# A change to a kernel

A Trainium2 kernel in raw Bass. Each change is traced through the code before it is run; then its result is given, and at the end why.

## The inputs

From the reference program:

~~~python
D_MODEL = 1024
BATCH = 1
SEQ = 256
DEPTH = 2
CTX_LEN = 256
GRID_W = 64
N_BRANCH = 3
BRANCH_W = D_MODEL // 2
RET_HEADS = 4
RET_DK = BRANCH_W // RET_HEADS
DIFF_HEADS = 4
DIFF_DV = BRANCH_W // DIFF_HEADS
DIFF_DQK = DIFF_DV // 2
MLP_GROUPS = 4
MLP_GW = BRANCH_W // MLP_GROUPS
CHUNK = 128
RET_CHUNK = 128
Q_BLOCK = 128
ROPE_BASE = 10000.0
EPS = 1e-6
KV_SIZES = (BRANCH_W, BRANCH_W, BRANCH_W, BRANCH_W)
REST_SIZES = (BRANCH_W,) * 7 + (N_BRANCH * D_MODEL,)
IN_SIZES = KV_SIZES + REST_SIZES
KV_COLS = 4 * BRANCH_W
IN_COLS = KV_COLS + 7 * BRANCH_W + N_BRANCH * D_MODEL
HEAD_DIM = 64
SB_HEADS = 8
FOX_HEADS = 8
DSA_HEADS = 8
DSA_KV_HEADS = 2
DSA_GROUP = DSA_HEADS // DSA_KV_HEADS
IDX_HEADS = 4
IDX_DIM = 64
BRANCH_WIDTH = SB_HEADS * HEAD_DIM
D_FF = 4 * D_MODEL
ROPE_THETA = 500000.0
ROT_DIM = HEAD_DIM // 4
TOPK_MAX = 256
NORM_EPS = 1e-6
COL_TOTAL = sum(COL_SIZES)
COL_SPLITS = tuple(sum(COL_SIZES[:i + 1]) for i in range(len(COL_SIZES) - 1))
def setup_inputs(seed=0):
    out = dict(first_inputs(seed))
    for name, value in second_inputs(seed + 1).items():
        if name != "x":
            out[name + "_2"] = value
    return out
def setup_inputs(seed=0):
    import zlib
    import numpy as np
    out = dict(_drawn_inputs(seed))
    spreads = {}
    factors = {'diff_lambda_k': 4.013, 'g_mix_2': 2.68, 'g_final_2': 2.712}
    for name, (base, spread) in spreads.items():
        noise = np.random.default_rng([zlib.crc32(name.encode()), seed]).standard_normal(out[name].shape)
        drawn = base * np.exp(spread * noise) if base else spread * noise
        out[name] = jnp.asarray(drawn.astype(out[name].dtype))
    for name, factor in factors.items():
        out[name] = (out[name] * factor).astype(out[name].dtype)
    return out
~~~

## The kernel

This version passes the check below. Parts that the changes do not touch are left out, as marked.

~~~python
import math
from contextlib import ExitStack, contextmanager
import numpy as np
import concourse.bass as bass
from concourse import mybir
F32, F32R, BF16, I32 = mybir.dt.float32, mybir.dt.float32r, mybir.dt.bfloat16, mybir.dt.int32
ACT, ALU, AX = mybir.ActivationFunctionType, mybir.AluOpType, mybir.AxisListType
P = 128
D = 1024
S = 256
TT = S // P
KT = D // P
# ... lines 13 to 16 left out
DEPTH = 2
W = 512
EPS = 1e-6
NEG = -1e30
# ... lines 21 to 25 left out
ROT = DH // 8
# ... lines 27 to 37 left out
    def __call__(self, sem, n=1):
# ... lines 39 to 53 left out
def constants():
# ... lines 55 to 57 left out
    def angles(dim):
        n = dim // 4
        inv = (np.float32(10000.0) ** (-np.arange(n, dtype=np.float32) / np.float32(n))).astype(np.float32)
        ang = np.concatenate([rows[:, None] * inv, cols[:, None] * inv], axis=-1)
        both = np.stack([np.cos(ang), np.sin(ang)], axis=1).astype(np.float32)
# ... lines 63 to 85 left out
    half = np.stack([np.eye(P), np.where(p[None, :] > p[:, None], NEG, 0),
                     np.where(p[:, None] >= p[None, :], NEG, 0)], axis=1).astype(np.float32)
    return parts, dist.reshape(P, -1), head.reshape(P, -1), half.reshape(P, -1)
def packs(inp, parts, half):
# ... lines 90 to 96 left out
    stage = [half, spread(inp["diff_lambda_q"]), spread(inp["diff_lambda_k"])]
    return dict(cond=cond, small=np.concatenate(small, axis=1), stage=np.concatenate(stage, axis=1),
                const=np.concatenate(list(parts.values()), axis=1), pos=by_part(inp["positions_2"][0]))
def build(nc, g, out):
# ... lines 101 to 110 left out
    with ExitStack() as ctx:
        def sem(name):
            return ctx.enter_context(nc.semaphore(name))
# ... lines 114 to 136 left out
        stage = sb_at("stage", [P, 3 * P + 8 * DH], F32, place["rtmp"])
        dq = stage[:, 3 * P:3 * P + 4 * DH].rearrange("p (a n) -> p a n", a=4)
        dk = stage[:, 3 * P + 4 * DH:].rearrange("p (a n) -> p a n", a=4)
# ... lines 140 to 181 left out
        half = sb("half", [P, 3, P], BF16)
        ident, later, every, upto = cst["ident"], cst["later"], cst["every"], cst["upto"]
        ident16, causal16, strict16 = half[:, 0], half[:, 1], half[:, 2]
# ... lines 185 to 192 left out
        modG = sb("modG", [P, DEPTH, KT, 2])
        n_small = DEPTH * (24 + 8 + 8 + 4 + 8 + 8 + 8 + NF)
        small = sb("small", [P, n_small])
        sm_at = np.cumsum([0, DEPTH * 24, DEPTH * 8, DEPTH * 8, DEPTH * 4, DEPTH * 8, DEPTH * 8, DEPTH * 8]).tolist()
        bmodT = small[:, sm_at[0]:sm_at[1]].rearrange("p (l k) -> p l k", l=DEPTH)
        gpreT = small[:, sm_at[1]:sm_at[2]].rearrange("p (l k) -> p l k", l=DEPTH)
        gpostT = small[:, sm_at[2]:sm_at[3]].rearrange("p (l k) -> p l k", l=DEPTH)
        bs = small[:, sm_at[3]:sm_at[4]].rearrange("p (l a) -> p l a", l=DEPTH)
        gT = small[:, sm_at[4]:sm_at[6]].rearrange("p (a l k) -> p a l k", a=2, l=DEPTH)
        logits = small[:, sm_at[6]:sm_at[7]]
        bfg = small[:, sm_at[7]:].rearrange("p (l n) -> p l n", l=DEPTH)
# ... lines 204 to 208 left out
        lgt = sb("lgt", [P, 6, DEPTH * 8])
        lg = sb("lg", [P, DEPTH, 2, H1])
        reachv = sb("reachv", [P, 4, 2, H1])
        lam = sb("lam", [P, 4])
        nlam = sb("nlam", [P, DEPTH])
        nmx = sb("nmx", [P, 4, 2])
        sums = sb("sums", [P, 2, 2])
        rsum = sb("rsum", [P, 2, 2])
        bst = sb("bst", [P, TT, 6])
        bag = sb("bag", [P, TT, 2])
        dev = sb("dev", [P, TT])
        gate2 = [sb_at(f"gate2_{n}", [P, TT, CH], F32, at) for n, at in enumerate((
            zb + 33792, zb + 37888, tb + 25600, place["cx"], place["cx"] + 4096))] + [gate2_5]
        assert TT * GL * 4 <= 33792
        posi = sb("posi", [P, TT], I32)
        ang = sb("ang", [P, 4, TT, ROT])
        rope_2 = sb("rope_2", [P, TT, 2, ROT])
        fg = sb("fg", [P, 3, TT, NF])
        wis = sb("wis", [P, TT, NI])
        mx8 = sb("mx8", [P, TT, 8])
        hsum = sb("hsum", [P, 2, TT, 2])
        hrec = sb("hrec", [P, 2, TT, 2])
        assert place["at"] <= nc.sbuf_usable_end, (place["at"], nc.sbuf_usable_end)
        g_banks = ctx.enter_context(nc.psum_tensor("G", [P, 4, CH], F32))
        a_banks = ctx.enter_context(nc.psum_tensor("A", [P, 4, CH], F32))
        G = [g_banks[:, i] for i in range(4)]
        A = [a_banks[:, i] for i in range(4)]
        HB = [A[2], A[3], G[2], G[3]]
        HB_EDGE = [A[2], A[3], A[2], A[3]]
        HB_OUT = [A[0], A[1], A[2], A[3]]
        HB_DOWN = [A[0], A[1], A[2], G[2]]
        PAIR = [a_banks[:, 0:2], g_banks[:, 2:4]]
        OUT = [A[2], A[3]]
# ... lines 242 to 248 stand in the diff
        mod_used, mod_copied = sem("mod_used"), sem("mod_copied")
        gate_ready = sem("gate_ready")
        gate_copied, squared = sem("gate_copied"), sem("squared")
        raw_full = [sem(f"raw_full{i}") for i in range(SLOTS)]
        hi_ready, lo_ready, weights_used = sem("hi_ready"), sem("lo_ready"), sem("weights_used")
        eps_set = sem("eps_set")
        act_step, dve_step = sem("act_step"), sem("dve_step")
        silu_c = sem("silu_c")
        lg_exp, lg_ready, lam_dot, lam_exp = sem("lg_exp"), sem("lg_ready"), sem("lam_dot"), sem("lam_exp")
        ang_ready, sin_ready = sem("ang_ready"), sem("sin_ready")
        projected, evacuated, out_projected, out_evacuated = (sem(n) for n in (
            "projected", "evacuated", "out_projected", "out_evacuated"))
        mod_turned, modT_ready = sem("mod_turned"), sem("modT_ready")
        ws_turned, wsT_ready = sem("ws_turned"), sem("wsT_ready")
        decay_exp, decay_built, reach_ready = (sem(n) for n in (
            "decay_exp", "decay_built", "reach_ready"))
        rms_ready, norm_ready, h_turned, h_high, h_split = (sem(n) for n in (
            "rms_ready", "norm_ready", "h_turned", "h_high", "h_split"))
        rstd_ready = sem("rstd_ready")
        ss_ready, x_updated, x_closed = sem("ss_ready"), sem("x_updated"), sem("x_closed")
        var_ready, dev_ready, topk_step = sem("var_ready"), sem("dev_ready"), sem("topk_step")
        rope_in, rope_done = sem("rope_in"), sem("rope_done")
        roped, turned, turned_copied = sem("roped"), sem("turned"), sem("turned_copied")
        state_v, state_sum, state_copied = sem("state_v"), sem("state_sum"), sem("state_copied")
        ret_scores, ret_weights, ret_cross, cross_read, ret_out, ret_read = (sem(n) for n in (
            "ret_scores", "ret_weights", "ret_cross", "cross_read", "ret_out", "ret_read"))
        diff_scores, diff_max, diff_exp, diff_mixed, diff_turned, diff_aT, diff_out, diff_read = (sem(n) for n in (
            "diff_scores", "diff_max", "diff_exp", "diff_mixed", "diff_turned", "diff_aT", "diff_out", "diff_read"))
        mlp_vn, mlp_mixed = sem("mlp_vn"), sem("mlp_mixed")
        branches_ready = sem("branches_ready")
        late_projected, late_evacuated, gates_ready = sem("late_projected"), sem("late_evacuated"), sem("gates_ready")
        split_turned, split_hi, split_lo = sem("split_turned"), sem("split_hi"), sem("split_lo")
        branch_out, merged, gate_spread = sem("branch_out"), sem("merged"), sem("gate_spread")
        idx_dots, idx_relu, idx_summed, selected = (sem(n) for n in ("idx_dots", "idx_relu", "idx_summed", "selected"))
        forget_in, forget_exp, forget_log, forget_ready, cum_out, cum_copied = (sem(n) for n in (
            "forget_in", "forget_exp", "forget_log", "forget_ready", "cum_out", "cum_copied"))
        sb_scores, sb_log, sb_soft, sb_cum, sb_weights = (sem(n) for n in (
            "sb_scores", "sb_log", "sb_soft", "sb_cum", "sb_weights"))
        sm_scores, sm_max, sm_exp, sm_turned, sm_copied = (sem(n) for n in (
            "sm_scores", "sm_max", "sm_exp", "sm_turned", "sm_copied"))
        sm_normed, heads_out = sem("sm_normed"), sem("heads_out")
# ... lines 290 to 296 stand in the diff
        assert slabs % SLOTS == 0
        assert TOPK == 8 * H2
        NARROW = (GL - FL - CH) // 2
        assert FL + CH + 2 * NARROW == GL and NARROW % 2 == 0
        FIRST = [(FL, CH), (FL + CH, NARROW), (FL + CH + NARROW, NARROW)]
        LATE = [MV, RG, DG, MU, MG]
        GATE_HOMES = [RK, RQ, DKc, DQ, RV, DV]
        Y_HOMES = [RG, DG]
        LATE_SLABS = (len(LATE) + len(GATE_HOMES)) * SLOTS
        STEPS = 3 * PAIRS
        LATE_FIRST = 7 * SLOTS - 2 * STEPS
        block = ctx.enter_context(nc.Block())
        @block.sync
        def _(sp):
            w = Tally(sp)
            def slab(mat, row, col, slot, n=CH):
                sp.wait_ge(lo_ready, w(lo_ready))
                src = mat[bass.ds(row, SLAB_K * P), bass.ds(col, n)].rearrange("(k p) n -> p k n", p=P)
                sp.dma_start(raw[:, slot, :, 0:n], src).then_inc(raw_full[slot], 16)
            def chunk(mat, row, col, n=CH):
                for s in range(SLOTS):
                    slab(mat, row + s * SLAB_K * P, col, s, n)
            flat = {k: g[k].rearrange("l r n -> (l r) n") for k in (
                "w_mod", "w_in", "w_out", "w_in_2", "w_out_2", "w_up_2", "w_down_2")}
            flat |= {k: g[k].rearrange("l b r n -> (l b r) n") for k in ("w_branch_out", "w_branch_2")}
            mods = {"n": 0}
            def mod_slab():
# ... lines 324 to 365 left out
            for l in range(DEPTH):
# ... lines 367 to 390 left out
        def _(pool):
            w = Tally(pool)
            pool.memset(wlo[:].bitcast(F32), 0.0).then_inc(lo_ready, SLOTS)
            def low_chunk(n):
                for s in range(SLOTS):
                    pool.wait_ge(hi_ready, w(hi_ready))
                    pool.tensor_tensor(wlo[:, s, :, 0:n], raw[:, s, :, 0:n], whi[:, s, :, 0:n].bitcast(F32), ALU.subtract)\
# ... lines 398 to 401 left out
            low_chunks((slabs - DEPTH * LAYER_SLABS) // SLOTS + 1)
            for l in range(DEPTH):
                low_chunk(NARROW)
                low_chunk(NARROW)
                low_chunks(LAYER_SLABS // SLOTS - 2 - (1 if l == DEPTH - 1 else 0))
        @block.scalar
        def _(act):
            w = Tally(act)
            def link(ins):
                ins.then_inc(act_step, 1)
                act.wait_ge(act_step, w(act_step))
# ... lines 413 to 519 left out
                                split(2 * n + 1)
                    return
                edge()
                for n in range(D // CH):
                    act.wait_ge(weights_used, w(weights_used))
                    split(2 * n)
                    for t in range(TT):
                        act.wait_ge(projected, w(projected))
                        act.activation(oproj[:, t, n * CH:(n + 1) * CH], G[2 * n + t][:], ACT.Copy).then_inc(out_evacuated, 1)
                    split(2 * n + 1)
            act.dma_start(cx[:], g["ctx"][0].rearrange("(t p) d -> p t d", p=P)).then_inc(ctx_in, 16)
            act.dma_start(const[:, 0:N_FIRST], g["p_const"][:, 0:N_FIRST]).then_inc(ident_in, 16)
            act.dma_start(small[:], g["p_small"]).then_inc(params_in, 16)
            act.wait_ge(eps_set, w(eps_set, 3))
            act.wait_ge(cond_in, w(cond_in, 16))
            act.activation(cond[:, :, 0:2], cT[:], ACT.Silu).then_inc(silu_c, 1)
            def tables(l):
                at = 0
                for part in dist_parts[l]:
                    n = part.shape[1] * TT * S
                    act.dma_start(part[:].rearrange("p a n -> p (a n)"), g["k_dist"][:, at:at + n]).then_inc(tables_in, 16)
                    at += n
                act.dma_start(wsins[l][:], g["mlp_w_s"][l].rearrange("a i j -> i a j")).then_inc(tables_in, 16)
            def mod_copy(bank, dst):
                act.wait_ge(mod_used, w(mod_used, SLOTS))
                act.activation(dst, bank[:, 0:MODN], ACT.Copy).then_inc(mod_copied, 1)
            def setup_rest():
# ... lines 547 to 553 stand in the diff
                    norm(cx)
                    for c in range(4):
                        mod_copy((A[0], A[1], G[0], G[1])[c], modrow[:, c])
                    split(0)
                    split(1)
                    act.wait_ge(modT_ready, w(modT_ready))
                stream_high(n, range(4) if n == 0 else (2, 3))
                if n == 0:
# ... lines 562 to 571 stand in the diff
                    for h in heads:
                        if h >= 2:
                            act.wait_ge(decay_built, w(decay_built))
                        act.activation(e[:, h % 2, 0], dists[l][0], ACT.Exp, scale=lg[:, l, 0, h:h + 1])
                        act.activation(e[:, h % 2, 1], dists[l][1], ACT.Exp, scale=lg[:, l, 1, h:h + 1]).then_inc(decay_exp, 1)
                if is_x:
                    pass_by(0)
                else:
                    evacuate(0, columns(z, RK), ACT.Copy)
                if n == 0:
                    mod_copy(A[2], moddrop[:, 0])
                    setup_rest()
                def reach(l):
                    for a in range(4):
                        for d in range(2):
                            ins = act.activation(reachv[:, a, d], lg[:, l, d], ACT.Exp,
                                                 scale=cst["reach"][:, 2 * a + d:2 * a + d + 1])
                    ins.then_inc(reach_ready, 1)
                heads_dst = [((cdkT[:] if a == 2 and not is_x else tT[:, a])[:, 2 * b:2 * b + 2], DH ** -0.5 if a == 3 else 1.0)
                             for a in range(4) for b in range(2)]
                def copy_heads(g):
                    act.wait_ge(turned, w(turned))
                    dst, scale = heads_dst[g]
                    act.activation(dst.rearrange("p h s -> p (h s)"), A[g % 2][:], ACT.Copy, scale=scale).then_inc(turned_copied, 1)
                def beside_rv(s):
                    copy_heads(s)
                def beside_dv(s):
# ... lines 599 to 605 left out
                        act.activation(cdkT[:, 2 * s - 2:2 * s].rearrange("p h s -> p (h s)"), A[2 - s][:], ACT.Copy)\
                           .then_inc(turned_copied, 1)
                        stream_high(3, (s - 1,))
                ctx_values = [cdv[:, t] for t in range(TT)]
                def copy_ws():
                    act.wait_ge(ws_turned, w(ws_turned))
                    act.activation(wsT[:].rearrange("p a i -> p (a i)"), A[0][:], ACT.Copy).then_inc(wsT_ready, 1)
                if is_x:
                    pass_by(1)
                else:
                    evacuate(1, columns(z, RQ if full else RV), ACT.Copy)
                if n == 0:
                    mod_copy(A[3], moddrop[:, 1])
                    copy_ws()
                    act.wait_ge(lg_ready, w(lg_ready))
                    act.wait_ge(tables_in, w(tables_in, 16 * N_TABLE[l]))
                    decays((0, 1), l)
                if n == 1:
                    act.wait_ge(x_updated, w(x_updated))
                def copy_states():
                    for h in range(H1):
                        act.wait_ge(state_sum, w(state_sum))
                        act.activation(state[:, h].rearrange("p d n -> p (d n)"), A[h % 4][:, 0:2 * DK1], ACT.Copy,
                                       scale=DK1 ** -0.5).then_inc(state_copied, 1)
                if is_x:
                    pass_by(0)
                else:
# ... lines 633 to 644 stand in the diff
                    act.wait_ge(x_updated, w(x_updated))
                    norm(x)
                    copy_states()
                    decays((2, 3), l)
                if is_x:
                    pass_by(1)
                else:
# ... lines 652 to 657 stand in the diff
                    evacuate(0, columns(z, RV), ACT.Copy, beside=beside_rv)
                    if n == 0:
                        mod_copy(A[2], modkept[2])
# ... lines 661 to 666 stand in the diff
                if not full:
                    continue
                for i in range(2 * (H1 + 1)):
                    late_slab(i, late_dst, G[2:4])
                m = H1 * TT
                nk = 2 * S if is_x else S
                late = 2 * (H1 + 1)
                if n == 3:
                    act.wait_ge(decay_built, w(decay_built, 2))
                for i in range(m + 2):
                    if i >= 2:
                        h, t = divmod(i - 2, TT)
                        act.wait_ge(diff_out, w(diff_out))
                        act.activation(o[:, 2, t, h * P:(h + 1) * P], G[i % 2][:, 0:P], ACT.Copy).then_inc(diff_read, 1)
                        act.activation(rtmp[:, 2 + t, h * P:(h + 1) * P], G[i % 2][:, 0:P], ACT.Square,
                                       accum_out=ss[:, 8 + t * H1 + h:9 + t * H1 + h]).then_inc(diff_read, 1)
                    if i < m:
                        act.wait_ge(diff_max, w(diff_max))
                        for b in range(2):
                            ins = act.activation(e[:, i % 2, b, 0:nk], A[2 * (i % 2) + b][:, 0:nk], ACT.Exp,
                                                 bias=nmx[:, i % 2, b:b + 1], accum_out=sums[:, i % 2, b:b + 1])
                        ins.then_inc(diff_exp, 1)
                        if i == 3:
                            act.wait_ge(var_ready, w(var_ready))
                            act.activation(dev[:], bag[:, :, 1], ACT.Sqrt, bias=eps[:]).then_inc(dev_ready, 1)
                        for _ in range(2):
# ... lines 693 to 727 left out
                def beside_merge(u):
                    if u < 2:
                        sigmoid(1 + 2 * u)
                    if u == 2 and n == 0:
                        act.wait_ge(x_in, w(x_in, 16))
                    if u == 2 and n < 2:
                        norm(cx if is_x else x)
                    if u == 3 and n == 1:
                        reach(1)
                        act.wait_ge(tables_in, w(tables_in, 16 * N_TABLE[1]))
# ... lines 738 to 752 left out
            def layer(l):
# ... lines 754 to 773 left out
                act.activation(fg[:, 1], fg[:, 1], ACT.Exp, scale=-1.0).then_inc(forget_exp, 1)
# ... lines 775 to 778 left out
                for i in range(STEPS + 2):
                    if 1 <= i <= STEPS:
                        j = i - 1
                        bank, own = PAIR[j % 2], tmp[:, j % 2]
                        if j < PAIRS:
                            act.wait_ge(sb_cum, w(sb_cum))
                            act.activation(own[:, 1], bank[:, :, 0:3 * P], ACT.Exp).then_inc(sb_weights, 1)
# ... lines 786 to 788 left out
                    if i < STEPS:
                        bank, own = PAIR[i % 2], tmp[:, i % 2]
                        if i < PAIRS:
                            act.wait_ge(sb_scores, w(sb_scores))
                            link(act.activation(own[:, 0], bank[:, :, 0:3 * P], ACT.Abs))
                            link(act.activation(own[:, 0], own[:, 0], ACT.Exp, scale=-1.0))
                            act.activation(own[:, 1], own[:, 0], ACT.Ln, bias=one[:]).then_inc(sb_log, 1)
                        else:
                            act.wait_ge(sm_max, w(sm_max))
                            for b in range(2):
                                for t, cols in enumerate((slice(0, P), slice(P, 3 * P))):
                                    ins = act.activation(bank[:, b, cols], bank[:, b, cols], ACT.Exp,
# ... lines 801 to 822 left out
                if l == DEPTH - 1:
# ... lines 824 to 858 left out
                for t in range(TT):
                    for n in range(D // CH):
                        if t == TT - 1:
                            act.wait_ge(weights_used, w(weights_used))
                            if l < DEPTH - 1:
                                split(2 * n)
                        act.wait_ge(ff_done, w(ff_done))
                        if l == DEPTH - 1:
# ... lines 867 to 870 left out
                if l < DEPTH - 1:
                    act.wait_ge(x_updated, w(x_updated, 2))
            for l in range(DEPTH):
                layer(l)
        @block.vector
        def _(dve):
            w = Tally(dve)
            def link(ins):
                ins.then_inc(dve_step, 1)
                dve.wait_ge(dve_step, w(dve_step))
# ... lines 881 to 889 left out
            def turned_low(scale, shift, banks=HB, quarters=range(4), pairs=h_pairs):
                for q in quarters:
# ... lines 892 to 894 left out
                    if shift is not None:
                        for k, part in parts:
                            ins = dve.tensor_scalar(hfull[:, k], part, scale(k), shift(k), ALU.mult, ALU.add)
                        link(ins)
                        both = slice(2 * q, 2 * q + 2)
                        ins = dve.tensor_tensor(low, hfull[:, both], high.bitcast(F32), ALU.subtract)
                    else:
                        for k, part in parts:
                            ins = dve.scalar_tensor_tensor(low[:, k % 2], part, scale(k), high[:, k % 2].bitcast(F32),
                                                           ALU.mult, ALU.subtract)
# ... lines 905 to 908 left out
            def gate_rows(bank, at, l):
                link(dve.tensor_tensor(modG[:, l], mod_ps(bank, KT, at), bmodT[:, l, 2 * KT:].unsqueeze(2).to_broadcast([P, KT, 2]), ALU.add))
# ... lines 911 to 913 left out
            def shift_scale(bank, l):
                link(dve.tensor_tensor(modT[:].rearrange("p c k a -> p (c k) a"), mod_ps(bank, 2 * KT),
                                       bmodT[:, l, 0:2 * KT].unsqueeze(2).to_broadcast([P, 2 * KT, 2]), ALU.add))
                return dve.scalar_tensor_tensor(modT[:, 1], modT[:, 1], 1.0, gpreT[:, l].unsqueeze(2).to_broadcast([P, KT, 2]),
                                                ALU.add, ALU.mult)
            def last_residual(src):
                for t in range(TT):
# ... lines 921 to 928 left out
                    for c in range(D // CH):
                        cols = slice(c * CH, (c + 1) * CH)
                        ins = dve.scalar_tensor_tensor(src[:, t, cols], G[2 * c + t][:], rstd[:, t:t + 1], src[:, t, cols],
                                                       ALU.mult, ALU.add)
                    ins.then_inc(x_updated, 1)
                w(out_projected, D // CH * TT)
            def residual(src):
# ... lines 936 to 943 left out
                for c in range(D // CH):
                    for t, bank in enumerate((A[2 + c], A[c])):
                        cols = slice(c * CH, (c + 1) * CH)
                        ins = dve.scalar_tensor_tensor(src[:, t, cols], bank[:], rstd[:, t:t + 1], src[:, t, cols],
                                                       ALU.mult, ALU.add)
                ins.then_inc(x_updated, 1)
            def split_low(dst_hi, dst_lo, banks=A):
                for n, (hi, lo) in enumerate(zip(dst_hi, dst_lo)):
                    dve.wait_ge(split_hi, w(split_hi))
                    dve.tensor_tensor(lo, banks[n % len(banks)][:], hi.bitcast(F32), ALU.subtract).then_inc(split_lo, 1)
            def two_kt(buf, n=KT):
                return [buf[:, 2 * q:2 * q + 2, :].rearrange("p k s -> p (k s)") for q in range(n // 2)]
            def rotate(x1, x2, cos, sin, temps):
# ... lines 957 to 961 left out
                dve.tensor_tensor(x1, a, b, ALU.subtract)
                return dve.tensor_tensor(x2, c, d, ALU.add)
            def merge(gate, part, then_norm=None, direct=(), split=True, edge=None):
                if split:
                    split_low([ap for b in range(3) for ap in two_kt(ohi[:, b], 4)],
                              [ap for b in range(3) for ap in two_kt(olo[:, b], 4)])
                for u in range(6):
                    n, b = divmod(u, 3)
                    if u in direct:
                        dve.wait_ge(late_evacuated, w(late_evacuated, TT))
                    else:
                        dve.wait_ge(gates_ready, w(gates_ready))
                    for t in range(TT):
                        dve.wait_ge(branch_out, w(branch_out))
                        bank = G[2 * (u % 2) + t]
                        if b == 0:
                            dve.tensor_tensor(part(t, n), bank[:], gate(2 * b + n, t), ALU.mult).then_inc(merged, 1)
                        else:
                            link(dve.tensor_tensor(bank[:], bank[:], gate(2 * b + n, t), ALU.mult))
                            dve.tensor_tensor(part(t, n), part(t, n), bank[:], ALU.add).then_inc(merged, 1)
                    if u == 3 and then_norm is not None:
                        norm(then_norm)
                    if u == 4:
                        split_low(two_kt(hhi)[0:2], two_kt(hlo)[0:2])
                split_low(two_kt(hhi)[2:4], two_kt(hlo)[2:4], A[2:4])
                if edge is not None:
                    edge()
# ... lines 989 to 1001 stand in the diff
                link(dve.reciprocal(den, den))
                link(dve.tensor_tensor(t1, u, den, ALU.mult))
                link(dve.tensor_tensor(t2_, t1, t1, ALU.mult))
                link(dve.tensor_scalar(acc, t2_, 2.0 / 19, None, ALU.mult))
                for n in range(17, 1, -2):
                    link(dve.scalar_tensor_tensor(acc, acc, 2.0 / n, t2_, ALU.add, ALU.mult))
# ... lines 1008 to 1018 stand in the diff
                    ins = dve.tensor_scalar(ang[:, 1, t], cst["inv2"], ang[:, 0, t, 0:1], None, ALU.mult)
                link(ins)
                big = 1.5 * 2.0 ** 23
                link(dve.tensor_scalar(ang[:, 3], ang[:, 1], 1.0 / (2 * math.pi), big, ALU.mult, ALU.add))
                link(dve.tensor_scalar(ang[:, 3], ang[:, 3], big, None, ALU.subtract))
                turn = [6.28125, 0.00193500518798828125, 2 * math.pi - 6.28125 - 0.00193500518798828125]
                src = ang[:, 1]
                for c in turn:
                    link(dve.scalar_tensor_tensor(ang[:, 2], ang[:, 3], -c, src, ALU.mult, ALU.add))
                    src = ang[:, 2]
# ... lines 1029 to 1034 stand in the diff
            for n, (is_x, l, full) in enumerate(PASSES):
                if n == 0:
                    dve.wait_ge(mod_turned, w(mod_turned))
                    shift_scale(A[0], l).then_inc(modT_ready, 1)
                    dve.wait_ge(modT_ready, w(modT_ready))
                def decays(heads, l):
                    for h in heads:
                        dve.wait_ge(decay_exp, w(decay_exp))
                        dve.tensor_tensor(e[:, h % 2, 0], e[:, h % 2, 0], dists[l][2], ALU.mult)
                        link(dve.tensor_tensor(e[:, h % 2, 1], e[:, h % 2, 1], dists[l][3], ALU.mult))
# ... lines 1045 to 1051 stand in the diff
                    decays((2, 3), l)
                def state_values():
                    dve.wait_ge(reach_ready, w(reach_ready))
                    for h in range(H1):
                        if h >= 2 and full:
                            dve.wait_ge(state_sum, w(state_sum))
                        for t in range(TT):
                            dst = e[:, h % 2, t] if full else z[:, h // 2, (RQ, DQ)[h % 2]:(RQ, DQ)[h % 2] + W].rearrange(
                                "p (t n) -> p t n", t=TT)[:, t]
                            for d in range(2):
                                ins = dve.tensor_scalar(dst[:, d * DK1:(d + 1) * DK1],
                                                        z[:, t, RV + h * DK1:RV + (h + 1) * DK1],
                                                        reachv[:, 2 * t, d, h:h + 1], None, ALU.mult)
                        ins.then_inc(state_v, 1)
                    dve.wait_ge(state_sum, w(state_sum, 2 if full else H1))
                if n == 2:
                    residual(x)
                    dve.wait_ge(evacuated, w(evacuated, 4 * TT))
                    state_values()
                    norm(x)
                    stream_low(3, (0, 1))
                    w(evacuated, 2 * TT)
                    continue
                if n == 0:
                    dve.wait_ge(tables_in, w(tables_in, 16 * N_TABLE[l]))
                    decays((0, 1), l)
                    dve.wait_ge(mod_turned, w(mod_turned))
# ... lines 1079 to 1084 stand in the diff
                                                             (DQ, 2 * H1, rope_d))):
                        v = z[:, :, col:col + W].rearrange("p t (h c n) -> p t h c n", h=heads, c=2)
                        for t in range(TT):
                            dve.wait_ge(rope_in, w(rope_in))
                            cos, sin = (table[:, t, a].unsqueeze(1).to_broadcast([P, heads, W // 2 // heads]) for a in range(2))
                            x1, x2 = (G[2 * (c % 2) + t][:].rearrange("p (h c n) -> p h c n", h=heads, c=2)[:, :, a] for a in range(2))
                            s1, s2 = (rtmp[:, 2 * t + a, 0:W // 2].rearrange("p (h n) -> p h n", h=heads) for a in range(2))
                            dve.tensor_tensor(s1, x1, sin, ALU.mult)
                            link(dve.tensor_tensor(s2, x2, sin, ALU.mult))
                            dve.tensor_tensor(x1, x1, cos, ALU.mult)
                            link(dve.tensor_tensor(x2, x2, cos, ALU.mult))
                            dve.tensor_tensor(v[:, t, :, 0], x1, s2, ALU.subtract)
                            dve.tensor_tensor(v[:, t, :, 1], x2, s1, ALU.add).then_inc(rope_done, 1)
                        dve.wait_ge(rope_done, w(rope_done, TT))
                    if n == 1:
                        dve.wait_ge(mod_turned, w(mod_turned))
                        shift_scale(A[2], 1).then_inc(modT_ready, 1)
                        gate_rows(A[2], 2 * KT, 1).then_inc(gate_ready, 1)
                        dve.wait_ge(modT_ready, w(modT_ready))
                        dve.wait_ge(gate_ready, w(gate_ready))
                    dve.wait_ge(evacuated, w(evacuated, 2 * TT))
                else:
                    dve.wait_ge(evacuated, w(evacuated, 5 * TT))
                    state_values()
                    dve.wait_ge(evacuated, w(evacuated, TT))
                for i in range(H1 + 1):
                    if i < H1:
                        dve.wait_ge(ret_scores, w(ret_scores))
                        dve.tensor_tensor(e[:, i % 2, 0], A[i % 2][:], decay[:, i], ALU.mult).then_inc(ret_weights, 1)
                    if i >= 1:
                        h = i - 1
                        if is_x:
# ... lines 1117 to 1122 left out
                            for t in range(TT):
                                part = e[:, h % 2, 1, t * P:(t + 1) * P]
                                ins = dve.scalar_tensor_tensor(part, cross[:, t, 1], reachv[:, 2 * t + 1, 1, h:h + 1], part,
                                                               ALU.mult, ALU.add)
# ... lines 1127 to 1131 left out
                        if is_x:
                            part = e[:, h % 2, 1, 0:TT * P].rearrange("p (t n) -> p t n", t=TT)
                            dve.tensor_tensor(res, inner, part, ALU.add).then_inc(ret_read, 1)
                        else:
                            dve.tensor_copy(res, inner).then_inc(ret_read, 1)
                def squares(b, at):
# ... lines 1138 to 1140 left out
                    return dve.tensor_reduce(ss[:, at:at + 8], sq, AX.X, ALU.add)
# ... lines 1142 to 1144 left out
                def mix(i):
# ... lines 1146 to 1148 left out
                    link(dve.tensor_tensor(rsum[:, i % 2, 1:2], rsum[:, i % 2, 1:2], nlam[:, l:l + 1], ALU.mult))
                    dve.scalar_tensor_tensor(e[:, i % 2, 0, 0:nk], e[:, i % 2, 1, 0:nk], rsum[:, i % 2, 1:2], e[:, i % 2, 0, 0:nk],
                                             ALU.mult, ALU.add).then_inc(diff_mixed, 1)
                for i in range(m + 1):
                    if i < m:
                        dve.wait_ge(diff_scores, w(diff_scores))
                        for b in range(2):
                            ins = dve.reduce_max(nmx[:, i % 2, b:b + 1], A[2 * (i % 2) + b][:, 0:nk], AX.X, negate=True)
# ... lines 1157 to 1167 left out
                    if i == 5:
                        dve.wait_ge(dev_ready, w(dev_ready))
                        link(dve.reciprocal(rstd[:, 0:TT], dev[:]))
                        for t in range(TT):
                            ins = dve.tensor_scalar(z[:, t, MV:MV + W], z[:, t, MV:MV + W], bag[:, t, 0:1], rstd[:, t:t + 1],
                                                    ALU.subtract, ALU.mult)
# ... lines 1174 to 1177 left out
                link(dve.tensor_scalar(rstd[:, 8:16], rstd[:, 8:16], 1.0 - (0.8 - 0.6 * math.exp(-0.3 * l)), None, ALU.mult))
# ... lines 1179 to 1183 left out
                for t in range(TT):
                    dve.wait_ge(mlp_mixed, w(mlp_mixed))
                    for b in range(4):
                        cols = slice(MU + b * P, MU + (b + 1) * P)
                        ins = dve.scalar_tensor_tensor(o[:, 1, t, b * P:(b + 1) * P], A[t][:, b * P:(b + 1) * P],
                                                       bs[:, l, b:b + 1], z[:, t, cols], ALU.add, ALU.mult)
# ... lines 1190 to 1194 left out
                if n == 0:
                    dve.wait_ge(x_in, w(x_in, 16))
                merge(lambda c, t: z[:, t, GATE_HOMES[c]:GATE_HOMES[c] + W], lambda t, h: z[:, t, Y_HOMES[h]:Y_HOMES[h] + W],
                      (x, cx, None, None)[n], (5,), edge=(lambda: stream_low(n + 1, (0, 1))) if n < 2 else None)
                if n == 1:
                    dve.wait_ge(tables_in, w(tables_in, 16 * N_TABLE[1]))
# ... lines 1201 to 1205 left out
            dve.wait_ge(sin_ready, w(sin_ready))
            def layer(l):
# ... lines 1208 to 1210 left out
                for t in range(TT):
                    cos, sin = (rope_2[:, t, c] for c in range(2))
# ... lines 1213 to 1223 left out
                for t in range(TT):
                    ins = dve.tensor_tensor(fg[:, 0, t], z2[:, t, FL:FL + NF], bfg[:, bass.ds(l, 1), :].rearrange("p a n -> p (a n)"), ALU.add)
# ... lines 1226 to 1231 left out
                for n in range(3):
                    ins = dve.tensor_tensor(fgw[:, :, n, 0:NF], fg[:, 2], fg[:, 1], ALU.subtract)
# ... lines 1234 to 1237 left out
                for h in range(NI):
                    dve.wait_ge(idx_relu, w(idx_relu))
                    for t in range(TT):
                        r = A[h][:, tiles[t]]
                        if h == 0:
                            ins = dve.tensor_scalar(work[:, tiles[t]], r, wis[:, t, h:h + 1], 0.0, ALU.mult, ALU.add)
                        else:
                            ins = dve.scalar_tensor_tensor(work[:, tiles[t]], r, wis[:, t, h:h + 1], work[:, tiles[t]],
                                                           ALU.mult, ALU.add)
                    link(ins)
                dve.tensor_tensor(work[:, 0:P], work[:, 0:P], causal16, ALU.add).then_inc(idx_summed, 1)
                link(dve.tensor_tensor(work[:, 2 * P:], work[:, 2 * P:], causal16, ALU.add))
# ... lines 1250 to 1261 left out
                link(dve.tensor_tensor(negr[:], cum[:, 0:S], negc[:], ALU.subtract))
                dve.tensor_copy(negc[PART:2 * PART], negr[PART:2 * PART])
                link(dve.tensor_copy(negm[2 * PART:], negr[2 * PART:]))
                dve.tensor_tensor(negc[2 * PART:], negr[2 * PART:], negm[2 * PART:], ALU.subtract).then_inc(cum_copied, 1)
                for i in range(STEPS + 2):
                    bank, own = PAIR[i % 2], tmp[:, i % 2]
                    if i < PAIRS:
                        dve.wait_ge(sb_log, w(sb_log))
                        dve.scalar_tensor_tensor(own[:, 0], bank[:, :, 0:3 * P], 0.0, own[:, 1], ALU.max, ALU.add)\
# ... lines 1271 to 1275 left out
                    elif i < STEPS:
                        dve.wait_ge(sm_scores, w(sm_scores))
                        for t, cols in enumerate(tiles):
                            ins = dve.reduce_max(nmx[:, 2 * (i % 2) + t], bank[:, :, cols], AX.X, negate=True)
# ... lines 1280 to 1291 left out
                for t in range(TT):
                    for c in range(D // CH):
                        dve.wait_ge(out_projected, w(out_projected))
                        cols = slice(c * CH, (c + 1) * CH)
                        ins = dve.tensor_tensor(x[:, t, cols], x[:, t, cols], G[2 * c + t][:], ALU.add)
# ... lines 1297 to 1305 left out
                def squared_low(j, high=uhi, low=ulo):
                    for n, (hi, lo) in enumerate(zip(two_kt(high, 4), two_kt(low, 4))):
                        dve.wait_ge(split_hi, w(split_hi))
                        dve.tensor_tensor(lo, UP[j % 2][n][:], hi.bitcast(F32), ALU.subtract).then_inc(split_lo, 1)
# ... lines 1310 to 1317 left out
                for t in range(TT):
                    for n in range(D // CH):
                        dve.wait_ge(ff_done, w(ff_done))
                        cols = slice(n * CH, (n + 1) * CH)
                        ins = dve.tensor_tensor(x[:, t, cols], x[:, t, cols], DOWN[n][t][:], ALU.add)
                        if l == DEPTH - 1:
                            ins.then_inc(x_closed, 1)
                    if l < DEPTH - 1:
# ... lines 1326 to 1337 left out
            for l in range(DEPTH):
                layer(l)
        @block.tensor
        def _(pe):
# ... lines 1342 to 1501 left out
            for n, (is_x, l, full) in enumerate(PASSES):
                if n == 0:
                    pe.wait_ge(silu_c, w(silu_c))
                    for c in range(4):
# ... lines 1506 to 1508 left out
                        for s in range(SLOTS):
                            mod_slab((A[0], A[1], G[0], G[1])[c])
                            if c >= 1 and s == 1:
                                if c == 1:
                                    pe.wait_ge(ident_in, w(ident_in, 16))
# ... lines 1514 to 1531 left out
                def turn_ws():
                    pe.wait_ge(tables_in, w(tables_in, 16 * N_TABLE[l]))
# ... lines 1534 to 1863 left out
            for l in range(DEPTH):
# ... lines 1865 to 1870 left out
def kernel(**inputs):
# ... lines 1872 to 1874 left out
    parts, dist, head, half = constants()
    inputs = {n: np.asarray(inputs[n]) for n in _INS}
    arrays = {n: inputs[n] for n in _LARGE} | {"k_dist": dist, "k_head": head}
    arrays |= {"p_" + n: a for n, a in packs(inputs, parts, half).items()}
# ... lines 1879 to 1883 left out
~~~

## The check

Each version is built for the chip and then run in the instruction-level simulator with its race detector on. The run must end, and the outputs must be finite and agree with the reference within bounds. A version can fail by a data race, a semaphore race, a deadlock, NaN or inf, wrong values, a read of memory that it has not written, or a refusal by the build. The simulator fills memory that was never written with NaN and refuses most reads of bytes that still belong to an earlier tile. The race detector takes semaphore waits and drains, with what follows from them, as order. Queue order serves between TensorE's matmuls and transposes, except in the row-tile case below; on another engine it does not order a compute instruction's write after an earlier compute instruction's read, whatever the distance. It also counts as data races, when nothing orders them, two engines on one PSUM bank and 32-partition quadrant, reads included; two matmuls from different row tiles of one tiling mode into one bank and quadrant; and two Pool instructions in which different Q7 cores both read or both write the same 16 partitions, the cores being counted from each operand's start partition. A wait on an engine's compute instruction covers its earlier compute instructions. Most reads of SBUF or PSUM bytes last written under another tensor's name are refused, padding included.

## Change 1, to the kernel above

~~~diff
--- before.py
+++ after.py
@@ -242,7 +242,7 @@
         UP = [[G[0], G[1]], [A[0], A[1]]]
         DOWN = [[A[2], A[3]], [G[2], G[3]]]
         cond_in, consts_in, params_in, ctx_in, x_in = (sem(n) for n in ("cond_in", "consts_in", "params_in", "ctx_in", "x_in"))
-        ident_in = sem("ident_in")
+        ident_in, stage_in = sem("ident_in"), sem("stage_in")
         tables_in, gains_in, final_in = sem("tables_in"), sem("gains_in"), sem("final_in")
         modz_full = [sem(f"modz_full{i}") for i in range(MODZ)]
         modw_full = [sem(f"modw_full{i}") for i in range(MODW)]
@@ -290,7 +290,7 @@
         ff_relu, ff_sq, ff_done, out_ready, out_stored = (sem(n) for n in (
             "ff_relu", "ff_sq", "ff_done", "out_ready", "out_stored"))
         PASSES = [(False, 0, True), (True, 0, True), (False, 1, False), (True, 1, True)]
-        N_CONST, N_TABLE = 3, (2, 3)
+        N_CONST, N_STAGE, N_TABLE = 1, 2, (2, 3)
         N_FIRST = sizes["ident"] + sizes["pick"]
         LAYER_SLABS = 15 * SLOTS + 12 + 8 + 8 * 8
         slabs = 3 * (17 * SLOTS + 12 + 8) + 4 * SLOTS + DEPTH * LAYER_SLABS
@@ -547,7 +547,6 @@
                 act.wait_ge(lg_ready, w(lg_ready))
                 act.activation(lgt[:, 2], lgt[:, 1], ACT.Exp, scale=-1.0).then_inc(lg_exp, 1)
                 act.wait_ge(lam_dot, w(lam_dot))
-                act.activation(lam[:], lam[:], ACT.Exp).then_inc(lam_exp, 1)
             for n, (is_x, l, full) in enumerate(PASSES):
                 if n == 0:
                     act.wait_ge(ctx_in, w(ctx_in, 16))
@@ -562,10 +561,7 @@
                     split(2)
                     split(3)
                     act.dma_start(const[:, N_FIRST:], g["p_const"][:, N_FIRST:]).then_inc(consts_in, 16)
-                    act.dma_start(stage[:], g["p_stage"]).then_inc(consts_in, 16)
-                    act.dma_start(posi[:], g["p_pos"]).then_inc(consts_in, 16)
                     tables(l)
-                    act.dma_start(x[:], g["x"][0].rearrange("(t p) d -> p t d", p=P)).then_inc(x_in, 16)
                 if n in (1, 2):
                     norm(oproj)
                 def decays(heads, l):
@@ -633,12 +629,11 @@
                     evacuate(0, columns(z, DKc), ACT.Copy)
                 if n == 0:
                     mod_copy(A[2], modkept[0])
+                    act.dma_start(stage[:], g["p_stage"]).then_inc(stage_in, 16)
+                    act.dma_start(posi[:], g["p_pos"]).then_inc(stage_in, 16)
                     decays((2, 3), l)
                     act.wait_ge(decay_built, w(decay_built, 2))
                     reach(l)
-                    act.wait_ge(ang_ready, w(ang_ready))
-                    act.activation(rope_2[:, :, 0, :], ang[:, 3], ACT.Sin)
-                    act.activation(rope_2[:, :, 1, :], ang[:, 2], ACT.Sin).then_inc(sin_ready, 1)
                 if n == 1:
                     mod_copy(A[0], modkept[4])
                 if n == 2:
@@ -652,6 +647,11 @@
                     evacuate(1, columns(z, DQ) if full else ctx_values, ACT.Copy, beside=None if full else beside_ctx_dv)
                 if n == 0:
                     mod_copy(A[3], modkept[1])
+                    act.wait_ge(lam_dot, w(lam_dot))
+                    act.activation(lam[:], lam[:], ACT.Exp).then_inc(lam_exp, 1)
+                    act.wait_ge(ang_ready, w(ang_ready))
+                    act.activation(rope_2[:, :, 0, :], ang[:, 3], ACT.Sin)
+                    act.activation(rope_2[:, :, 1, :], ang[:, 2], ACT.Sin).then_inc(sin_ready, 1)
                 if n == 1:
                     mod_copy(A[1], modkept[5])
                 if full:
@@ -661,6 +661,7 @@
                     evacuate(1, columns(z, DV) if is_x else ctx_values, ACT.Copy, beside=beside_dv)
                     if n == 0:
                         mod_copy(A[3], modkept[3])
+                        act.dma_start(x[:], g["x"][0].rearrange("(t p) d -> p t d", p=P)).then_inc(x_in, 16)
                 late_dst = [columns(z, c) for c in LATE + GATE_HOMES]
                 if n == 0:
                     copy_states()
@@ -989,13 +990,9 @@
             dve.memset(eps[:], EPS).then_inc(eps_set, 1)
             dve.memset(one[:], 1.0).then_inc(eps_set, 1)
             dve.memset(cond[:], 0.0).then_inc(eps_set, 1)
-            def setup():
-                dve.wait_ge(consts_in, w(consts_in, 16 * N_CONST))
-                dve.tensor_copy(half[:].rearrange("p a n -> p (a n)"), stage[:, 0:3 * P])
+            def decay_rates():
                 link(dve.tensor_copy(lgt[:, 0], logits))
                 dve.scalar_tensor_tensor(lgt[:, 1], lgt[:, 0], -1.0, lgt[:, 0], ALU.mult, ALU.max).then_inc(lg_ready, 1)
-                link(dve.tensor_tensor(dq, dq, dk, ALU.mult))
-                dve.tensor_reduce(lam[:], dq, AX.X, ALU.add).then_inc(lam_dot, 1)
                 dve.wait_ge(lg_exp, w(lg_exp))
                 u, den, t1, t2_, acc = lgt[:, 2], lgt[:, 3], lgt[:, 4], lgt[:, 5], lgt[:, 3]
                 link(dve.tensor_scalar(den, u, 2.0, None, ALU.add))
@@ -1008,11 +1005,12 @@
                 link(dve.scalar_tensor_tensor(acc, acc, 2.0, t1, ALU.add, ALU.mult))
                 link(dve.tensor_scalar(t1, lgt[:, 0], 0.0, None, ALU.min))
                 dve.tensor_tensor(lg[:].rearrange("p l d h -> p (l d h)"), t1, acc, ALU.subtract).then_inc(lg_ready, 1)
-                dve.wait_ge(lam_exp, w(lam_exp))
-                for l in range(DEPTH):
-                    start = 0.8 - 0.6 * math.exp(-0.3 * l)
-                    link(dve.tensor_tensor(nlam[:, l:l + 1], lam[:, 2 * l + 1:2 * l + 2], lam[:, 2 * l:2 * l + 1], ALU.subtract))
-                    link(dve.tensor_scalar(nlam[:, l:l + 1], nlam[:, l:l + 1], -start, None, ALU.add))
+            def other_constants():
+                dve.wait_ge(consts_in, w(consts_in, 16 * N_CONST))
+                dve.wait_ge(stage_in, w(stage_in, 16 * N_STAGE))
+                dve.tensor_copy(half[:].rearrange("p a n -> p (a n)"), stage[:, 0:3 * P])
+                link(dve.tensor_tensor(dq, dq, dk, ALU.mult))
+                dve.tensor_reduce(lam[:], dq, AX.X, ALU.add).then_inc(lam_dot, 1)
                 pos = ang[:, 0, :, 0]
                 link(dve.tensor_copy(pos, posi[:]))
                 for t in range(TT):
@@ -1029,6 +1027,11 @@
                 link(dve.tensor_scalar(ang[:, 2], ang[:, 2], math.pi, -math.pi, ALU.min, ALU.max))
                 link(dve.scalar_tensor_tensor(ang[:, 3], ang[:, 2], -1.0, ang[:, 2], ALU.mult, ALU.max))
                 dve.tensor_scalar(ang[:, 3], ang[:, 3], -1.0, math.pi / 2, ALU.mult, ALU.add).then_inc(ang_ready, 1)
+                dve.wait_ge(lam_exp, w(lam_exp))
+                for l in range(DEPTH):
+                    start = 0.8 - 0.6 * math.exp(-0.3 * l)
+                    link(dve.tensor_tensor(nlam[:, l:l + 1], lam[:, 2 * l + 1:2 * l + 2], lam[:, 2 * l:2 * l + 1], ALU.subtract))
+                    link(dve.tensor_scalar(nlam[:, l:l + 1], nlam[:, l:l + 1], -start, None, ALU.add))
             dve.wait_ge(ctx_in, w(ctx_in, 16))
             norm(cx)
             dve.wait_ge(params_in, w(params_in, 16))
@@ -1045,7 +1048,7 @@
                         dve.tensor_tensor(decay[:, h], e[:, h % 2, 0], e[:, h % 2, 1], ALU.add).then_inc(decay_built, 1)
                 stream_low(n, range(4) if n == 0 else (2, 3))
                 if n == 0:
-                    setup()
+                    decay_rates()
                 if n == 1:
                     residual(cx)
                 if n == 3:
@@ -1079,6 +1082,7 @@
                     gate_rows(A[1], 0, l).then_inc(gate_ready, 1)
                     dve.wait_ge(gate_ready, w(gate_ready))
                     decays((2, 3), l)
+                    other_constants()
                 dve.wait_ge(evacuated, w(evacuated, 2 * TT if n < 3 else 0))
                 if is_x:
                     for c, (col, heads, table) in enumerate(((RK, H1, rope_r), (RQ, H1, rope_r), (DKc, 2 * H1, rope_d),
~~~

### Trace

1. The diff, hunk by hunk.
- Semaphores: `stage_in` is added beside `ident_in`.
- Counts: `N_CONST` goes from 3 to 1 and `N_STAGE = 2` is new.
- Scalar, `setup_rest`: the line `act.activation(lam[:], lam[:], ACT.Exp).then_inc(lam_exp, 1)` is removed, and nothing else in that body.
- Scalar, n == 0 after `split(3)`: the DMAs of `stage`, `posi` and `x` leave; `const` and `tables(l)` stay.
- Scalar, after `mod_copy(A[2], modkept[0])`: the `stage` and `posi` DMAs arrive on `stage_in`; the two `Sin` activations leave.
- Scalar, after `mod_copy(A[3], modkept[1])`: a `lam_dot` wait, the Exp of `lam`, the `ang_ready` wait and both `Sin` activations arrive.
- Scalar, after `mod_copy(A[3], modkept[3])`: the `x` DMA arrives.
- Vector: `setup` becomes `decay_rates` (`lgt`, `lg`) and `other_constants` (`half`, `lam`, `nlam`, `ang`). The first is called after `stream_low`, the second after `decays((2, 3), l)`.

2. `decay_rates` on Vector. It reads `logits`, a slice of `small`, which was loaded with `params_in`. The line `dve.wait_ge(params_in, w(params_in, 16))` precedes the pass loop, so the dropped `consts_in` wait takes nothing from it. It posts `lg_ready` = 1, waits for `lg_exp` 1, and later posts `lg_ready` = 2. Scalar's `setup_rest` waits for `lg_ready` and posts `lg_exp`. That handshake works, because the Exp of `lgt[:, 1]` comes before any other wait in `setup_rest`.

3. The rest of `setup_rest`. Does a wait stay behind without its activation? The hunk header is `-547,7 +547,6`, one line fewer. The context line directly above the removed one is unmarked: `act.wait_ge(lam_dot, w(lam_dot))`. After the change `setup_rest` therefore consists of the `lg_ready` wait, the Exp with `lg_exp`, and the `lam_dot` wait. The `Tally` form gives the running total, as the paired uses show (`w(lg_ready)` twice for two posts). This wait therefore asks for `lam_dot` >= 1.

4. Who posts `lam_dot`? The only printed increment is `dve.tensor_reduce(lam[:], dq, AX.X, ALU.add).then_inc(lam_dot, 1)`, now inside `other_constants`. Vector's order in pass 0 is:
- `stream_low(0, range(4))`, then `decay_rates()`;
- `tables_in` wait for 16 * 2 = 32, then `decays((0, 1), l)`;
- `mod_turned` wait, `gate_rows`, `decays((2, 3), l)`;
- `other_constants()`.

5. Can Vector get through `decays((0, 1), l)`? For h = 0 it runs `dve.wait_ge(decay_exp, w(decay_exp))`, a target of 1. `decay_exp` is posted by Scalar's own `decays`, whose first call is `decays((0, 1), l)` under the fourth `if n == 0` of the pass loop. That stands after `evacuate(1, ...)`, `mod_copy(A[3], moddrop[:, 1])`, `copy_ws()` and the `lg_ready` wait. All of these follow `setup_rest()` in Scalar's program.

6. The cycle in numbers. Scalar sits in `setup_rest` at `lam_dot` >= 1 with the value 0. Vector sits in `decays` at `decay_exp` >= 1 with the value 0. Scalar posts `decay_exp` only after the first wait, and Vector posts `lam_dot` only after the second.

7. Is there another way round? `other_constants` waits for `stage_in` >= 32 before it posts `lam_dot`. Those two DMAs are issued by Scalar after `mod_copy(A[2], modkept[0])`, further still beyond `setup_rest`. Even if Vector somehow reached that function, `lam_dot` would stay 0. A second closed loop thus runs through `stage_in`.

8. The added wait. `act.wait_ge(lam_dot, w(lam_dot))` before the moved Exp is the second tally of `lam_dot` in Scalar, so it asks for 2. `other_constants` is called once and posts one increment. No printed line supplies a second, so this would stop Scalar as well, had the first not done so.

9. The moved `stage` DMA. `stage` lies at `place["rtmp"]`, and `rtmp` is written by Vector in the rope code only when `is_x`, which pass 0 is not. The first printed pass-0 writer is the Square with output `rtmp[:, 2 + t, ...]`, beside the diff heads. Earlier users may be in the omitted lines; this DMA is never issued in the run anyway, since it follows step 3's wait.

10. `reach(l)` on Scalar. It reads `cst["reach"]`. Formerly the `decay_built` chain put it after Vector's `consts_in` wait in `setup`. Now Vector waits for `consts_in` in `other_constants`, after the decays. Where is the order for `const`? Whether the `tables_in` wait supplies it is not settled here: the Trainium skill's DMA page says completion is not FIFO per issuing engine. Whether TensorE waits for `consts_in` ahead of something Scalar waits for lies in omitted lines. The read is a possible race, but it also comes after the stuck wait.

11. The moved `x` DMA and `nlam`. Vector's `x_in` wait before `merge` and Scalar's at `u == 2` both still follow the new issue place and ask for 16, so the count agrees. `nlam` is written before the first `mix` of pass 0 in Vector's program. Both places are past the stall.

12. Could an earlier fault come first? Before `setup_rest`, the change only omits three DMAs on Scalar and shortens Vector's setup. `const` and the tables are issued as before, and `lgt` and `lg` keep their links. No new access appears there. Any waits of TensorE on `consts_in` are unseen; if there are some and they use `N_CONST`, 16 is supplied.

13. Weighing. The leftover `lam_dot` wait in `setup_rest` blocks Scalar on every schedule, and Vector then blocks on `decay_exp`. The unmatched second tally is a further hang, and the `const` read is a possible race that lies beyond the stall. The forecast is a deadlock in pass 0.

Verdict before the run: it deadlocks (chance of passing: 2 in 100).

### Result

The version deadlocked.

~~~text
DeadlockException: Deadlock detected!
simulate(): machine quiescent with 30 timeline(s) still parked — deadlock:
  core 0 I-1330: parked on SemWait { wait: SyncWait { sync_type: semaphore, id: 130, ant_name: Some("hi_ready"), wait_mode: sem_ge_reg, wait_value: None, wait_reg: Some("Pool_tmp_1327") }, receive_overhead_ns: 35 }
  core 0 I-1494: parked on SemWait { wait: SyncWait { sync_type: semaphore, id: 139, ant_name: Some("lam_dot"), wait_mode: sem_ge_imm, wait_value: Some(1), wait_reg: None }, receive_overhead_ns: 4 }
  core 0 I-214: parked on SemWait { wait: SyncWait { sync_type: semaphore, id: 131, ant_name: Some("lo_ready"), wait_mode: sem_ge_imm, wait_value: Some(13), wait_reg: None }, receive_overhead_ns: 0 }
  core 0 I-4609: parked on SemWait { wait: SyncWait { sync_type: semaphore, id: 151, ant_name: Some("decay_exp"), wait_mode: sem_ge_imm, wait_value: Some(1), wait_reg: None }, receive_overhead_ns: 7 }
[cut]
~~~

## Trying a fix

Steps 3 to 6 found it: `lam_dot` at 1 is Scalar's leftover wait in `setup_rest`, `decay_exp` at 1 Vector's. Deleting that wait also cures step 8's second tally. Vector's `consts_in` wait moves ahead of its decays, so `decay_built` orders step 10's `const` read again.

~~~diff
--- before.py
+++ after.py
@@ -547,5 +547,4 @@
                 act.wait_ge(lg_ready, w(lg_ready))
                 act.activation(lgt[:, 2], lgt[:, 1], ACT.Exp, scale=-1.0).then_inc(lg_exp, 1)
-                act.wait_ge(lam_dot, w(lam_dot))
             for n, (is_x, l, full) in enumerate(PASSES):
                 if n == 0:
@@ -1007,5 +1006,4 @@
                 dve.tensor_tensor(lg[:].rearrange("p l d h -> p (l d h)"), t1, acc, ALU.subtract).then_inc(lg_ready, 1)
             def other_constants():
-                dve.wait_ge(consts_in, w(consts_in, 16 * N_CONST))
                 dve.wait_ge(stage_in, w(stage_in, 16 * N_STAGE))
                 dve.tensor_copy(half[:].rearrange("p a n -> p (a n)"), stage[:, 0:3 * P])
@@ -1050,4 +1048,5 @@
                 if n == 0:
                     decay_rates()
+                    dve.wait_ge(consts_in, w(consts_in, 16 * N_CONST))
                 if n == 1:
                     residual(cx)
~~~

The one remaining `lam_dot` wait asks for 1, after Scalar has issued both stage loads and posted the decays that Vector needs. Vector posts `ang_ready` before it waits for `lam_exp`, so that handshake closes. The `const` load is issued before `setup_rest`, so the moved wait can be met. The remaining risk is an access to `rtmp`, `x` or `half` in left-out lines that relied on the old, earlier loads. A pass is more likely than not. Chance of passing: 70 in 100.

The patched version passed the check.

The run confirms that the patch, not run on a chip, cures the deadlock; the moved loads stay where the change put them. No run tested the moved `consts_in` wait alone, so the race of step 10 is not proven. That wait gives up part of the freedom the change gained: Vector now waits for `const` before its decays. A wait on Scalar just before `reach(l)`, with Vector's own wait kept in `other_constants` for its read of `cst["inv2"]`, would leave the decays free of it.

## Why change 1 failed

The deciding rule is from the code: a semaphore wait cannot pass before its increment, and here each increment stands behind the other engine's wait in program order. In the passing kernel, `setup` posted `lam_dot` before Vector's decays, so the same wait was met. A chip would hang too (not run), as the hang page's unsatisfiable set of waits describes.

The trace in hindsight. The forecast was right, and steps 3 to 6 decided it. Step 8's second wait, for 2 against a single post, is not reached in the failing run; the patched version has one wait and one post. Step 10 left a doubt about the `const` read in `reach`, resting on omitted TensorE lines. No run shows that race; the patched version orders the read through Vector's `consts_in` wait and `decay_built`, which closes the doubt for it but does not prove that the race existed. Step 9 left `rtmp` users to omitted lines; the patched version keeps that DMA place and passes.

To carry over. When a producer and its consumer are moved later on two engines, check that the consumer's wait moved with it and was not left at the old place, and count waits against posts. Then check what each moved block's old waits also ordered.
